# A change to a kernel

A Trainium2 kernel in Tile. Each change is traced through the code before it is run; then its result is given, and at the end why.

## The inputs

From the reference program:

~~~python
D_MODEL = 1024
BATCH = 1
SEQ = 1024
DEPTH = 2
DEC_BATCH = 8
DEC_SEQ = 1
PAST_LEN = 1024
PAGE_SIZE = 128
N_META = 16
N_A = DEPTH // 2
N_B = DEPTH - N_A
POOL_WINDOWS = (2, 4, 8, 16)
N_POOL_GROUPS = len(POOL_WINDOWS)
POOL_GC = D_MODEL // N_POOL_GROUPS
MAX_POOL = max(POOL_WINDOWS)
POOL_STATE = MAX_POOL - 1
HEAD_DIM = 64
N_HEADS = D_MODEL // HEAD_DIM
N_KV_HEADS = 4
GROUP = N_HEADS // N_KV_HEADS
KV_DIM = N_KV_HEADS * HEAD_DIM
WINDOW = 128
BLOCK = 128
ATTN_SCALE = HEAD_DIM ** -0.5
D_FF = 2816
CONV_W = 3
ALPHA = (2.0 * DEPTH) ** 0.25
BETA = (8.0 * DEPTH) ** -0.25
LN_EPS = 1e-5
NEG = -1e30
kernel_name = "yoco_pool_swa_sink_convffn_step"
_drawn_inputs = setup_inputs
def setup_inputs(seed: int = 0) -> dict:
    key = jax.random.key(seed)
    ks = jax.random.split(key, 26)
    nrm = jax.random.normal
    f32 = jnp.float32
    kv_col_scale = jnp.concatenate([jnp.ones((KV_DIM,), f32), jnp.full((KV_DIM,), BETA, f32)])
    return {
        "x_prompt": nrm(ks[0], (BATCH, SEQ, D_MODEL), f32),
        "x_sample": nrm(ks[1], (DEC_BATCH, DEC_SEQ, D_MODEL), f32),
        "state_pool": nrm(ks[2], (N_A, DEC_BATCH, POOL_STATE, D_MODEL), f32),
        "state_conv": nrm(ks[3], (DEPTH, DEC_BATCH, CONV_W - 1, D_FF), f32),
        "state_k_win": nrm(ks[4], (DEC_BATCH, WINDOW, N_KV_HEADS, HEAD_DIM), f32),
        "state_v_win": nrm(ks[5], (DEC_BATCH, WINDOW, N_KV_HEADS, HEAD_DIM), f32),
        "meta_tokens": nrm(ks[6], (N_META, D_MODEL), f32),
        "pool_w": nrm(ks[7], (N_A, N_POOL_GROUPS, POOL_GC, POOL_GC), f32) * (POOL_GC ** -0.5) * BETA,
        "pool_scale": 1.0 + 0.1 * nrm(ks[8], (N_A, D_MODEL), f32),
        "w_kv": nrm(ks[9], (D_MODEL, 2 * KV_DIM), f32) * (D_MODEL ** -0.5) * kv_col_scale,
        "b_kv": 0.02 * nrm(ks[10], (2 * KV_DIM,), f32),
        "attn_w_q": nrm(ks[11], (N_B, D_MODEL, N_HEADS * HEAD_DIM), f32) * (D_MODEL ** -0.5),
        "attn_b_q": 0.02 * nrm(ks[12], (N_B, N_HEADS * HEAD_DIM), f32),
        "attn_sinks": 0.5 * nrm(ks[13], (N_B, N_HEADS), f32),
        "attn_w_o": nrm(ks[14], (N_B, N_HEADS * HEAD_DIM, D_MODEL), f32) * ((N_HEADS * HEAD_DIM) ** -0.5) * BETA,
        "attn_b_o": 0.02 * nrm(ks[15], (N_B, D_MODEL), f32),
        "ffn_w_in": nrm(ks[16], (DEPTH, D_MODEL, 2 * D_FF), f32) * (D_MODEL ** -0.5),
        "ffn_conv_w": nrm(ks[17], (DEPTH, CONV_W, D_FF), f32) * (CONV_W ** -0.5),
        "ffn_conv_b": 0.02 * nrm(ks[18], (DEPTH, D_FF), f32),
        "ffn_w_out": nrm(ks[19], (DEPTH, D_FF, D_MODEL), f32) * (D_FF ** -0.5) * BETA,
        "ln_mix_g": 1.0 + 0.05 * nrm(ks[20], (DEPTH, D_MODEL), f32),
        "ln_mix_b": 0.02 * nrm(ks[21], (DEPTH, D_MODEL), f32),
        "ln_ffn_g": 1.0 + 0.05 * nrm(ks[22], (DEPTH, D_MODEL), f32),
        "ln_ffn_b": 0.02 * nrm(ks[23], (DEPTH, D_MODEL), f32),
    }
def setup_inputs(seed=0):
    import zlib
    import numpy as np
    out = dict(_drawn_inputs(seed))
    spreads = {}
    factors = {'meta_tokens': 4.21,
     'attn_b_q': 64.0,
     'attn_sinks': 41.341,
     'attn_b_o': 3.982,
     'ffn_conv_b': 8.0}
    for name, (base, spread) in spreads.items():
        noise = np.random.default_rng([zlib.crc32(name.encode()), seed]).standard_normal(out[name].shape)
        drawn = base * np.exp(spread * noise) if base else spread * noise
        out[name] = __import__('jax').numpy.asarray(drawn.astype(out[name].dtype))
    for name, factor in factors.items():
        out[name] = (out[name] * factor).astype(out[name].dtype)
    return out
~~~

## The kernel

This version passes the check below.

~~~python
from contextlib import ExitStack, nullcontext
import concourse.bass as bass
import concourse.tile as tile
from concourse import mybir
from concourse._compat import with_exitstack
F32 = mybir.dt.float32
F32R = mybir.dt.float32r
AF = mybir.ActivationFunctionType
ALU = mybir.AluOpType
AX = mybir.AxisListType
P = 128
D = 1024
KT = D // P
SEQ = 1024
NMETA = 16
NS = 8
DFF = 2816
NF = DFF // P
ALPHA = 2.0 ** 0.5
EPS = 1e-5
NEG = -1e30
WINDOWS = (2, 4, 8, 16)
HALO = 16
CH = (2, 3, 3)
NCH = len(CH)
BLK0 = [sum(CH[:i]) for i in range(NCH)]
WP = [n * P for n in CH]
LEAD = [NMETA + NS] + [0] * (NCH - 1)
WX = [WP[i] + LEAD[i] for i in range(NCH)]
MOFF = NMETA - 2
NV = NS + 2
C_PSC = 0
C_LN = C_PSC + 8
C_CV = C_LN + 64
C_BQ = C_CV + 2 * 4 * NF
C_BK = C_BQ + 8
C_BO = C_BK + 2
NCOL = C_BO + 8
C_XS = 0
C_IC = C_XS + 8 * NS
C_SP = C_IC + 4 * NMETA
NCOL0 = C_SP + 4 * NS * 3
def r32(ap):
    return ap.bitcast(F32)
@with_exitstack
def trunk_kernel(ctx: ExitStack, tc: tile.TileContext, ins: dict, outs: dict):
    nc = tc.nc
    pool = ctx.enter_context(tc.tile_pool(name="sb", bufs=1))
    psum = ctx.enter_context(tc.tile_pool(name="ps", bufs=1, space=bass.MemoryType.PSUM))
    def bank(name, tag="mm"):
        return psum.tile([P, 512], F32, tag=tag, bufs=6 if tag == "mm" else 2, name=name)
    def tmp(shape, name, dt=F32):
        return pool.tile(shape, dt, tag="tmp", bufs=8, name=name)
    def ltmp(shape, name, dt=F32):
        return pool.tile(shape, dt, tag="lt", bufs=5, name=name)
    def tiny(shape, name):
        return pool.tile(shape, F32, tag="tiny", bufs=6, name=name)
    def hslot(shape, name, dt=F32R):
        return pool.tile(shape, dt, tag="h", bufs=12, name=name)
    cols = pool.tile([P, NCOL], F32, name="cols")
    ident = pool.tile([P, P], F32, name="ident")
    mask = pool.tile([P, 2, 256], F32, name="mask")
    nsink = pool.tile([P, 16], F32, name="nsink")
    sinkv = pool.tile([P, 2], F32, name="sinkv")
    ones = pool.tile([P, P], F32R, name="ones")
    epsc = pool.tile([P, 1], F32, name="epsc")
    cr = pool.tile([P, NF, NCH, 2], F32, name="carry")
    gs = pool.tile([P, NF, NS], F32, name="gs")
    pre = pool.tile([P, NF, NS], F32, name="pre")
    kb0 = pool.tile([P, 2, NMETA + NS], F32, name="kb0")
    q32 = pool.tile([P, 8, NV], F32, name="q32")
    def xh_tile(c, m, name, dt=F32R):
        return pool.tile([P, WX[c]], dt, tag=f"xh{c}_{m}", name=f"{name}{c}_{m}")
    xh = [[xh_tile(c, m, "xh") for m in range(KT)] for c in range(NCH)]
    xl = [pool.tile([P, KT, WX[c]], F32R, name=f"xl{c}") for c in range(NCH)]
    def col(i):
        return cols[:, i:i + 1]
    def load_w(src, name, tag="w", pieces=1, w=None):
        raw = pool.tile([P, 1024], F32, tag="raw", bufs=2, name=f"raw_{name}")
        nc.sync.dma_start(raw, src)
        if w is None:
            w = pool.tile([P, 2, 1024], F32R, tag=tag, bufs={"w": 4, "wo": 2}.get(tag, 1), name=f"w_{name}")
        n = 1024 // pieces
        for i in range(pieces):
            s = slice(i * n, (i + 1) * n)
            nc.scalar.copy(w[:, 0, s], raw[:, s])
            nc.gpsimd.tensor_tensor(w[:, 1, s], raw[:, s], r32(w[:, 0, s]), ALU.subtract)
        return w
    halves = tc.dram_tile([4, P, 2, 1024], F32, name="halves")
    def split_ahead():
        srcs = [ins["wk"][i] for i in range(2)] + [ins["wv"][:, 1024 * i:1024 * (i + 1)] for i in range(2)]
        for i, src in enumerate(srcs):
            for a, e in ((0, 384), (384, 768), (768, 1024)):
                lo = ltmp([P, e - a], f"sl{i}_{a}", F32R)
                nc.sync.dma_start(r32(lo), src[:, a:e])
                hi = ltmp([P, e - a], f"sh{i}_{a}", F32R)
                nc.scalar.copy(hi, r32(lo))
                nc.gpsimd.tensor_tensor(lo, r32(lo), r32(hi), ALU.subtract)
                nc.sync.dma_start(halves[i][:, 0, a:e], r32(hi))
                nc.sync.dma_start(halves[i][:, 1, a:e], r32(lo))
                yield
    def load_halves(i, name):
        w = pool.tile([P, 2, 1024], F32R, tag="w", bufs=4, name=f"w_{name}")
        nc.sync.dma_start(r32(w), halves[i])
        return w
    def mm3(out, wts, movs):
        n = len(wts)
        for k in range(n):
            (wh, wl), (mh, ml) = wts[k], movs[k]
            nc.tensor.matmul(out, lhsT=wh, rhs=mh, start=(k == 0), stop=False)
            nc.tensor.matmul(out, lhsT=wh, rhs=ml, start=False, stop=False)
            nc.tensor.matmul(out, lhsT=wl, rhs=mh, start=False, stop=(k == n - 1))
    def wparts(w, nk=KT):
        return [(w[:, 0, k * P:(k + 1) * P], w[:, 1, k * P:(k + 1) * P]) for k in range(nk)]
    def xparts(c, c0, c1):
        return [(xh[c][k][:, c0:c1], xl[c][:, k, c0:c1]) for k in range(KT)]
    def colsum(parts, W, name, on_pe, own=False, split=False, pairs=False, step=KT):
        ps = bank(f"ps_{name}", "ln")[:, :W]
        if on_pe:
            n = KT // 2 if pairs else KT
            for k in range(n):
                if pairs:
                    t = hslot([P, W], f"pr{k}_{name}", F32)
                    (nc.gpsimd if k < n // 2 else nc.vector).tensor_tensor(t, parts(2 * k), parts(2 * k + 1), ALU.add)
                else:
                    t = parts(k)
                nc.tensor.matmul(ps, lhsT=r32(ones), rhs=t, start=(k == 0), stop=(k == n - 1))
            return ps
        s = [None, None]
        for m in range(0, KT, 2):
            i = m // 2 % 2
            a, b = parts(m), parts(m + 1)
            eng = nc.vector if split and i else nc.gpsimd
            if s[i] is None:
                s[i] = a if own else ltmp([P, W], f"s{i}_{name}")
                eng.tensor_tensor(s[i], a, b, ALU.add)
            else:
                eng.tensor_tensor(s[i], s[i], a, ALU.add)
                eng.tensor_tensor(s[i], s[i], b, ALU.add)
            if (m + 2) % step == 0 and m + 2 < KT:
                yield
        s, s1 = s
        nc.gpsimd.tensor_tensor(s, s, s1, ALU.add)
        sh = ltmp([P, W], f"sh_{name}", F32R)
        sl = ltmp([P, W], f"sl_{name}", F32R)
        nc.scalar.copy(sh, s)
        nc.vector.tensor_tensor(sl, s, r32(sh), ALU.subtract)
        nc.tensor.matmul(ps, lhsT=ones, rhs=sh, start=True, stop=False)
        nc.tensor.matmul(ps, lhsT=ones, rhs=sl, start=False, stop=True)
        return ps
    def exp_tables():
        tc.keep_in_program_order(nc.scalar.preload_act_table_set("natural_log_exp_and_others"))
    marks = []
    def layer_norm(*args, **kw):
        for _ in ln_steps(*args, **kw):
            pass
    def ln_steps(z, W, lni, c, xo, name, out=None, on_pe=False, on_pool=(), lnexp=False, split=False, fin=False):
        again = isinstance(z, list)
        if not again:
            zt, z = z, [z[:, m, :] for m in range(KT)]
        mu = yield from colsum(lambda m: z[m], W, "mu" + name, on_pe, split=split, pairs=fin)
        yield
        def sq(m):
            zm = z[m]
            d = nc.vector.tensor_tensor(zm, zm, mu, ALU.subtract)
            if m == KT - 1:
                marks.append(d.ins)
            t = (hslot if fin else ltmp)([P, W], f"sq_{name}_{m}", F32)
            nc.scalar.activation(t, zm, AF.Square)
            return t
        var = yield from colsum(sq, W, "var" + name, on_pe, own=True, split=split, step=2 if again else KT)
        yield
        rstd = ltmp([P, W], f"rstd_{name}")
        if lnexp:
            nc.scalar.activation(rstd, var, AF.Ln, bias=epsc)
            nc.scalar.activation(rstd, rstd, AF.Exp, scale=-0.5)
        else:
            nc.scalar.activation(rstd, var, AF.Sqrt, bias=epsc)
            nc.vector.reciprocal(rstd, rstd)
        yield
        for m in range(KT):
            g, b = col(C_LN + 16 * lni + m), col(C_LN + 16 * lni + 8 + m)
            zm = z[m]
            y = ltmp([P, W], f"y_{name}_{m}") if again else zm
            if m in on_pool:
                nc.gpsimd.tensor_tensor(y, zm, rstd, ALU.mult)
                zm = y
                if again:
                    xh[c][m] = xh_tile(c, m, "xa")
                if fin:
                    nc.gpsimd.tensor_scalar(zm, zm, g, b, ALU.mult, ALU.add)
                else:
                    nc.scalar.activation(zm, zm, AF.Identity, bias=b, scale=g)
                if out is None:
                    h, l = xh[c][m][:, xo:xo + W], xl[c][:, m, xo:xo + W]
                    nc.scalar.copy(h, zm)
                    nc.gpsimd.tensor_tensor(l, zm, r32(h), ALU.subtract)
            else:
                nc.vector.scalar_tensor_tensor(y, zm, g, rstd, ALU.mult, ALU.mult)
                zm = y
                if again:
                    xh[c][m] = xh_tile(c, m, "xa")
                if out is not None:
                    nc.scalar.activation(zm, zm, AF.Identity, bias=b)
                else:
                    h, l = xh[c][m][:, xo:xo + W], xl[c][:, m, xo:xo + W]
                    nc.scalar.activation(h, zm, AF.Identity, bias=b)
                    nc.vector.scalar_tensor_tensor(l, zm, b, r32(h), ALU.add, ALU.subtract)
            if m % 2 == 1:
                if out is not None:
                    nc.sync.dma_start(out[:, m - 1:m + 1, :], zt[:, m - 1:m + 1, :])
                yield
    def acc_tile(c, W, name):
        return pool.tile([P, KT, W], F32, tag=f"acc{c}", name=name)
    def pool_raw(c, g):
        Wr = HALO + WP[c]
        r0 = NMETA + BLK0[c] * P
        raw = pool.tile([P, 2, Wr], F32, tag="wo" if g == 3 else "raw", bufs=2, name=f"praw{c}_{g}")
        nc.sync.dma_start(raw, ins["xq"][:, 2 * g:2 * g + 2, r0:r0 + Wr])
        return raw
    W0 = HALO + NMETA + WP[0]
    raw0 = pool.tile([P, KT, W0], F32, tag="acc1", name="raw0")
    pw = [hslot([P, 2, 2, P], f"pw{g}", F32) for g in range(4)]
    cols0 = ltmp([P, NCOL0], "cols0")
    spt = tmp([P, 4, NS, 15], "spt")
    for k0, k1 in ((0, 2), (6, 8)):
        nc.sync.dma_start(raw0[:, k0:k1], ins["xq"][:, k0:k1, :W0])
        if k0 == 0:
            nc.sync.dma_start(cols0, ins["cols0"])
            nc.sync.dma_start(pw[0], ins["pw"][:, :512])
            nc.sync.dma_start(pw[1], ins["pw"][:, 512:1024])
    nc.sync.dma_start(cols, ins["cols"])
    nc.sync.dma_start(raw0[:, 2:6], ins["xq"][:, 2:6, :W0])
    nc.sync.dma_start(spt, ins["sp"])
    nc.sync.dma_start(pw[2], ins["pw"][:, 1024:1536])
    nc.sync.dma_start(pw[3], ins["pw"][:, 1536:])
    xst = cols0[:, C_XS:C_XS + 8 * NS].rearrange("p (k s) -> p k s", s=NS)
    invc = cols0[:, C_IC:C_IC + 4 * NMETA].rearrange("p (g t) -> p g t", g=4)
    spl = cols0[:, C_SP:C_SP + 12 * NS].rearrange("p (k s r) -> p k s r", s=NS, r=3)
    nc.vector.memset(r32(ones), 1.0 / D)
    nc.vector.memset(epsc, EPS)
    def pool_chunk(c):
        W = WX[c]
        z = acc_tile(c, W, f"zp{c}")
        Ws = WP[c] + (NMETA if c == 0 else 0)
        p0 = HALO + Ws - WP[c]
        if c == 0:
            dsm = ltmp([P, KT, NS], "dsm")
        raws, curs, last = {}, {}, {}
        def sums(g):
            raws[g] = raw0[:, 2 * g:2 * g + 2, :] if c == 0 else pool_raw(c, g)
            for kk in range(2):
                k = 2 * g + kk
                mk = hslot if c and g == 3 else tmp
                bufs = [mk([P, HALO + Ws], f"pt{i}_{c}_{k}", F32) for i in range(1 if g == 0 else 2)]
                cur, sh, lo, i = raws[g][:, kk, :], 1, 0, 0
                while sh < WINDOWS[g]:
                    lo += sh
                    eng = nc.gpsimd if g == 3 or sh == 4 else nc.vector
                    eng.tensor_tensor(bufs[i][:, lo:], cur[:, lo:], cur[:, lo - sh:HALO + Ws - sh], ALU.add)
                    cur, sh, i = bufs[i], sh * 2, 1 - i
                curs[k] = cur
        def rest(g):
            w, raw = WINDOWS[g], raws[g]
            dt = hslot([P, 2, W], f"pd{c}_{g}", F32)
            ks = slice(2 * g, 2 * g + 2)
            for kk in range(2):
                x, cur = raw[:, kk, :], curs[2 * g + kk]
                if c == 0:
                    nc.vector.tensor_tensor(dt[:, kk, :NMETA], cur[:, HALO:HALO + NMETA], invc[:, g, :], ALU.mult)
                    nc.vector.tensor_tensor(dt[:, kk, :NMETA], dt[:, kk, :NMETA], x[:, HALO:HALO + NMETA], ALU.subtract)
                last[g] = nc.vector.scalar_tensor_tensor(dt[:, kk, LEAD[c]:], cur[:, p0:], 1.0 / w, x[:, p0:], ALU.mult, ALU.subtract).ins
            if c == 0:
                if w == 2:
                    nc.vector.tensor_tensor(dsm[:, ks], spl[:, ks, :, 2], xst[:, ks], ALU.add)
                else:
                    st = spl[:, ks] if g == 1 else spt[:, 2 * g - 4:2 * g - 2, :, 16 - w:]
                    nc.vector.tensor_reduce(dsm[:, ks], st, AX.X, ALU.add)
                    nc.vector.tensor_tensor(dsm[:, ks], dsm[:, ks], xst[:, ks], ALU.add)
                nc.vector.scalar_tensor_tensor(dt[:, :, NMETA:NMETA + NS], dsm[:, ks], 1.0 / w, xst[:, ks], ALU.mult, ALU.subtract)
            yield
            nc.scalar.mul(z[:, ks, LEAD[c]:], raw[:, :, p0:], ALPHA)
            if c == 0:
                nc.scalar.mul(z[:, ks, :NMETA], raw[:, :, HALO:HALO + NMETA], ALPHA)
                nc.scalar.mul(z[:, ks, NMETA:NMETA + NS], xst[:, ks], ALPHA)
            for e in range(2):
                m = 2 * g + e
                ps = bank(f"pp{c}_{m}")[:, :W]
                for kk in range(2):
                    nc.tensor.matmul(ps, lhsT=pw[g][:, kk, e, :], rhs=dt[:, kk, :], start=(kk == 0), stop=(kk == 1))
                nc.vector.scalar_tensor_tensor(z[:, m, :], ps, col(C_PSC + m), z[:, m, :], ALU.mult, ALU.add)
        sums(3)
        for g in range(4):
            with tc.issue_after(last[g - 1]) if c == 0 and g else nullcontext():
                if g < 3:
                    sums(g)
                r = rest(g)
                next(r)
            next(r, 0)
        return z
    def cvc(L, j, f):
        return C_CV + (L * 4 + j) * NF + f
    def ffn_pre(L):
        st = pool.tile([P, NF, 2, NS], F32, tag="tmp", bufs=8, name=f"st{L}")
        nc.sync.dma_start(st, ins["sc"][L])
        def bc(j):
            return cols[:, cvc(L, j, 0):cvc(L, j, 0) + NF].rearrange("p (f o) -> p f o", o=1).broadcast_to([P, NF, NS])
        nc.gpsimd.tensor_tensor(pre, st[:, :, 0, :], bc(0), ALU.mult)
        nc.gpsimd.tensor_tensor(pre, pre, bc(3), ALU.add)
        nc.gpsimd.tensor_tensor(st[:, :, 1, :], st[:, :, 1, :], bc(1), ALU.mult)
        nc.gpsimd.tensor_tensor(pre, pre, st[:, :, 1, :], ALU.add)
    silu = []
    def ffn(L, first_w):
        gx0 = [0 if L == 0 or c else MOFF for c in range(NCH)]
        ux0 = [0 if L == 0 or c else NMETA for c in range(NCH)]
        lead = [WX[c] - ux0[c] - WP[c] for c in range(NCH)]
        UW = [WX[c] - ux0[c] for c in range(NCH)]
        wg, wu = first_w
        hts, wos, acc = {}, {}, {}
        def ffn1(f, c, wg, wu):
            W, WG, n = UW[c], WX[c] - gx0[c], WP[c]
            pg = bank(f"pg{L}_{f}_{c}")[:, :WG]
            mm3(pg, wparts(wg), xparts(c, gx0[c], WX[c]))
            pu = bank(f"pu{L}_{f}_{c}")[:, :W]
            mm3(pu, wparts(wu), xparts(c, ux0[c], WX[c]))
            w0, w1, w2, b = (col(cvc(L, j, f)) for j in range(4))
            ct = tmp([P, W], f"c{L}_{f}_{c}")
            if c == 0 and L == 0:
                ns = NMETA + n
                g = tmp([P, 2 + ns], f"g{L}_{f}_{c}")
                nc.gpsimd.memset(g[:, 0:2], 0.0)
                nc.scalar.copy(g[:, 2:2 + NMETA], pg[:, :NMETA])
                nc.scalar.copy(gs[:, f, :], pg[:, NMETA:NMETA + NS])
                nc.scalar.copy(g[:, 2 + NMETA:], pg[:, NMETA + NS:])
                t1 = tmp([P, ns], f"t{L}_{f}_{c}")
                nc.gpsimd.tensor_scalar(t1, g[:, 0:ns], w0, b, ALU.mult, ALU.add)
                nc.vector.scalar_tensor_tensor(t1, g[:, 1:1 + ns], w1, t1, ALU.mult, ALU.add)
                nc.vector.scalar_tensor_tensor(ct[:, :NMETA], g[:, 2:2 + NMETA], w2, t1[:, :NMETA], ALU.mult, ALU.add)
                nc.vector.scalar_tensor_tensor(ct[:, NMETA + NS:], g[:, 2 + NMETA:], w2, t1[:, NMETA:], ALU.mult, ALU.add)
            else:
                ns = n
                g = tmp([P, 2 + n], f"g{L}_{f}_{c}")
                if c == 0:
                    nc.scalar.copy(g[:, 0:2], pg[:, 0:2])
                    nc.scalar.copy(gs[:, f, :], pg[:, 2:2 + NS])
                else:
                    nc.gpsimd.tensor_copy(g[:, 0:2], cr[:, f, c - 1, :])
                nc.scalar.copy(g[:, 2:], pg[:, WG - n:])
                cc = ct[:, lead[c]:]
                nc.gpsimd.tensor_scalar(cc, g[:, 0:n], w0, b, ALU.mult, ALU.add)
                nc.vector.scalar_tensor_tensor(cc, g[:, 1:1 + n], w1, cc, ALU.mult, ALU.add)
                nc.vector.scalar_tensor_tensor(cc, g[:, 2:], w2, cc, ALU.mult, ALU.add)
            nc.gpsimd.tensor_copy(cr[:, f, c, :], g[:, ns:ns + 2])
            if c == 0:
                nc.vector.scalar_tensor_tensor(ct[:, lead[0] - NS:lead[0]], gs[:, f, :], w2, pre[:, f, :], ALU.mult, ALU.add)
            silu.append(nc.scalar.activation(ct, ct, AF.Silu).ins)
            nc.vector.tensor_tensor(ct, ct, pu, ALU.mult)
            ht = hslot([P, 2, W], f"h{L}_{f}_{c}")
            nc.scalar.copy(ht[:, 0, :], ct)
            nc.vector.tensor_tensor(ht[:, 1, :], ct, r32(ht[:, 0, :]), ALU.subtract)
            hts[f, c] = ht
        def ffn2(gi, c):
            fs = (2 * gi, 2 * gi + 1)
            W = UW[c]
            if gi == 0:
                acc[c] = acc_tile(c, W, f"acc{L}_{c}")
            for m in range(KT):
                ps = bank(f"po{L}_{gi}_{c}_{m}")[:, :W]
                wts = [(wos[f][:, 0, m * P:(m + 1) * P], wos[f][:, 1, m * P:(m + 1) * P]) for f in fs]
                mm3(ps, wts, [(hts[f, c][:, 0, :], hts[f, c][:, 1, :]) for f in fs])
                a = acc[c][:, m, :]
                if gi == 0:
                    h, l = r32(xh[c][m][:, ux0[c]:]), r32(xl[c][:, m, ux0[c]:])
                    nc.vector.scalar_tensor_tensor(a, h, ALPHA, ps, ALU.mult, ALU.add)
                    nc.vector.scalar_tensor_tensor(a, l, ALPHA, a, ALU.mult, ALU.add)
                else:
                    nc.vector.tensor_tensor(a, a, ps, ALU.add)
        def ffn2_last(gi, c):
            f0, f1 = 2 * gi, 2 * gi + 1
            W, n, done = UW[c], 4, {}
            def part(m, f, start):
                if start:
                    done[m] = bank(f"po{L}_{gi}_{c}_{m}")[:, :W]
                ms = slice(m * P, (m + 1) * P)
                ht = hts[f, c]
                for i, (s, t) in enumerate(((0, 0), (0, 1), (1, 0))):
                    nc.tensor.matmul(done[m], lhsT=wos[f][:, s, ms], rhs=ht[:, t, :], start=(start and i == 0), stop=(not start and i == 2))
            for m in range(n):
                part(m, f0, True)
            for m in range(KT):
                if m >= n:
                    part(m, f0, True)
                part(m, f1, False)
                nc.vector.tensor_tensor(acc[c][:, m, :], acc[c][:, m, :], done[m], ALU.add)
        def ffn_ln(c):
            o0 = 0 if c == 0 else NS + BLK0[c] * P
            fin = L == 1 and c == NCH - 1
            return ln_steps(acc[c], UW[c], 2 * L + 1, c, ux0[c], f"f{L}{c}", out=outs["yT"][:, :, o0:o0 + UW[c]] if L == 1 else None,
                            on_pe=fin, on_pool=() if fin else (6, 7), lnexp=c >= NCH - 2, split=True, fin=fin)
        def load_wo(f, tag="wo"):
            wos[f] = load_w(ins["wout"][L, f], f"wo{L}_{f}", tag)
        def load_in(f, tag="w"):
            return load_w(ins["win"][L, f], f"g{L}_{f}", tag), load_w(ins["win"][L, NF + f], f"u{L}_{f}", tag)
        win = {0: first_w, 1: load_in(1), 2: load_in(2, "wo")}
        for c in range(NCH):
            for f in range(3):
                ffn1(f, c, *win[f])
        win[3] = load_in(3)
        load_wo(0)
        load_wo(1)
        gi = 0
        ahead = split_ahead() if L == 0 else iter(())
        for f in range(3, NF - 2):
            win[f + 1] = load_in(f + 1)
            for c in range(NCH):
                ffn1(f, c, *win[f])
                if c == 1 and f > 4:
                    with tc.issue_after(silu[-1]):
                        next(ahead, 0)
            if f == 3 or f % 2 == 0:
                for c in range(NCH):
                    ffn2(gi, c)
                gi += 1
                load_wo(2 * gi)
                load_wo(2 * gi + 1)
        win[NF - 1] = load_in(NF - 1)
        lns = []
        for c in range(NCH):
            ffn1(NF - 2, c, *win[NF - 2])
            if c == 0:
                for cc in range(NCH):
                    ffn2(gi, cc)
                load_wo(NF - 2)
                load_wo(NF - 1)
            ffn1(NF - 1, c, *win[NF - 1])
            if c == NCH - 1:
                exp_tables()
                for _ in lns[0]:
                    if L == 1:
                        break
            ffn2_last(gi + 1, c)
            lns = lns + [ffn_ln(c)]
            if c == NCH - 2:
                for _ in range(2):
                    next(lns[-1])
            else:
                if L == 1 and c == NCH - 1:
                    next(lns[1])
                    next(lns[1])
                    with tc.issue_after(marks[-1]):
                        for _ in lns[0]:
                            pass
                for _ in lns[-1]:
                    pass
                lns = []
        nc.sync.dma_start(outs["ncp"][L], cr[:, :, NCH - 1, :])
        nc.sync.dma_start(outs["ncs"][L], gs)
    first = None
    exp_tables()
    for c in range(NCH):
        z = pool_chunk(c)
        layer_norm(z, WX[c], 0, c, 0, f"m0{c}", on_pe=(c < 2), on_pool=(6, 7), lnexp=True)
        if c == 1:
            first = (load_w(ins["win"][0, 0], "g0_0"), load_w(ins["win"][0, NF], "u0_0"))
            ffn_pre(0)
    for t, n in ((ident, "ident"), (mask, "mask"), (nsink, "sinkb")):
        nc.sync.dma_start(t, ins[n])
    nc.sync.dma_start(sinkv[:80], ins["sinkv"])
    nc.gpsimd.tensor_scalar(nsink, nsink, -1.0, None, ALU.mult)
    ffn(0, first)
    nc.sync.dma_start(outs["npp"], ins["xtail"])
    nc.sync.dma_start(outs["nps"][:, :14 * D], ins["spn"][:, D:])
    nc.sync.dma_start(outs["nps"][:, 14 * D:], ins["xsn"])
    nc.sync.dma_start(outs["nco"], ins["sco"])
    nc.sync.dma_start(outs["kold"], ins["kn"][:, 256:])
    nc.sync.dma_start(outs["vold"], ins["vn"][:, 256:])
    KS = [pool.tile([P, 2, 9 * P], F32R, tag="wo", bufs=2, name=f"KS{c}") for c in range(2)]
    V0 = pool.tile([P, 1 + CH[0], 2, 256], F32R, tag="acc0", name="V0")
    V1 = pool.tile([P, 8 - CH[0], 2, 256], F32R, tag="acc2", name="V1")
    def vblk(b):
        return V0[:, b] if b <= CH[0] else V1[:, b - 1 - CH[0]]
    bvb = hslot([P, 256], "bvb", F32)
    nc.sync.dma_start(bvb, ins["bv"])
    wk = [load_halves(i, f"wk{i}") for i in range(2)]
    wv = [load_halves(2 + i, f"wv{i}") for i in range(2)]
    for i in range(2):
        nc.gpsimd.memset(r32(KS[i][:, :, :P]), 0.0)
    nc.gpsimd.memset(r32(V0[:, 0]), 0.0)
    def proj_k(c, i):
        ps = bank(f"pk{c}_{i}")[:, :WX[c]]
        mm3(ps, wparts(wk[i]), xparts(c, 0, WX[c]))
        b = col(C_BK + i)
        if c == 0:
            n0 = LEAD[0]
            nc.scalar.activation(kb0[:, i, :n0], ps[:, :n0], AF.Identity, bias=b)
        d0 = P + BLK0[c] * P
        segs = [(LEAD[c], WX[c], d0)] + ([(0, LEAD[0], 0)] if c == 0 else [])
        for a, e, o in segs:
            for hf in range(2):
                rs, os_ = slice(64 * hf, 64 * hf + 64), slice(64 - 64 * hf, 128 - 64 * hf)
                hi = KS[i][rs, hf, o:o + e - a]
                nc.scalar.activation(hi, ps[rs, a:e], AF.Identity, bias=b[rs])
                nc.vector.scalar_tensor_tensor(KS[i][os_, hf, o:o + e - a], ps[rs, a:e], b[rs], r32(hi), ALU.add, ALU.subtract)
        if c == NCH - 1:
            kt = tmp([P, P], f"kout{i}")
            nc.scalar.activation(kt, ps[:, WX[c] - P:], AF.Identity, bias=b)
            nc.sync.dma_start(outs["kp"][:, i, :], kt)
    vb0 = ltmp([P, 256], "vb0")
    def proj_v(c):
        blks = ([(0, 0, LEAD[0])] if c == 0 else []) + [(1 + BLK0[c] + j, LEAD[c] + j * P, P) for j in range(CH[c])]
        for bi, x0, M in blks:
            ps = bank(f"pv{bi}")
            n = 0
            for k in range(KT):
                w = wv[k // 4]
                ws = slice((k % 4) * 256, (k % 4 + 1) * 256)
                for xx, s in ((xh[c][k], 0), (xl[c][:, k], 0), (xh[c][k], 1)):
                    nc.tensor.matmul(ps[:M, :256], lhsT=xx[:, x0:x0 + M], rhs=w[:, s, ws], start=(n == 0), stop=(n == 3 * KT - 1))
                    n += 1
            v = vb0 if bi == 0 else tmp([P, 256], f"v{bi}")
            vt = vblk(bi)
            nc.vector.tensor_tensor(v[:M], ps[:M, :256], bvb[:M], ALU.add)
            nc.scalar.copy(vt[:M, 0, :], v[:M])
            nc.vector.tensor_tensor(vt[:M, 1, :], v[:M], r32(vt[:M, 0, :]), ALU.subtract)
            if bi == 8:
                nc.sync.dma_start(outs["vp"], v)
            yield
    O = {}
    class Q:
        def __init__(self, c, t, w):
            self.c, self.t, self.x0 = c, t, (MOFF if c == 0 else 0)
            self.W, self.n, self.done = WX[c] - self.x0, WP[c], 0
            self.ps = bank(f"pq{c}_{t}")[:, :self.W]
            self.q1 = hslot([P, 2, self.n], f"q1_{c}_{t}")
            self.q2 = hslot([P, 2, self.n], f"q2_{c}_{t}")
            self.w = w
        def slice(self, upto):
            mv = xparts(self.c, self.x0, WX[self.c])
            wt = wparts(self.w)
            for n in range(self.done, upto):
                k, i = divmod(n, 3)
                nc.tensor.matmul(self.ps, lhsT=wt[k][i // 2], rhs=mv[k][i % 2], start=(n == 0), stop=(n == 3 * KT - 1))
            self.done = upto
            if upto == 3 * KT:
                self.finish()
        def finish(self):
            ps, t = self.ps, self.t
            b = col(C_BQ + t)
            if self.c == 0:
                nc.scalar.activation(q32[:, t, :], ps[:, :NV], AF.Identity, bias=b)
            pq = ps[:, self.W - self.n:]
            for i in range(2):
                rs, os_ = slice(64 * i, 64 * i + 64), slice(64 - 64 * i, 128 - 64 * i)
                hi = self.q1[rs, i, :]
                nc.scalar.activation(hi, pq[rs], AF.Identity, bias=b[rs])
                nc.sync.dma_start(r32(self.q2[os_, i, :]), r32(hi))
            for i in range(2):
                rs, os_ = slice(64 * i, 64 * i + 64), slice(64 - 64 * i, 128 - 64 * i)
                hi, lo = self.q1[rs, i, :], self.q2[rs, i, :]
                nc.vector.scalar_tensor_tensor(lo, pq[rs], b[rs], r32(hi), ALU.add, ALU.subtract)
                nc.sync.dma_start(r32(self.q1[os_, i, :]), r32(lo))
    def att_s(u, q):
        c, t, j = u
        ps = bank(f"s{c}_{t}_{j}")
        e = tmp([P, 2, 257], f"e{c}_{t}_{j}")
        mx = tiny([P, 2, 2], f"mx{c}_{t}_{j}")
        kb = BLK0[c] + j
        for i in range(2):
            o = ps[:, 256 * i:256 * i + 256]
            kk = KS[t // 4][:, i, kb * P:kb * P + 256]
            nc.tensor.matmul(o, lhsT=q.q1[:, i, j * P:(j + 1) * P], rhs=kk, start=True, stop=False)
            nc.tensor.matmul(o, lhsT=q.q2[:, i, j * P:(j + 1) * P], rhs=kk, start=False, stop=True)
        ns = nsink[:, 2 * t:2 * t + 2]
        nc.gpsimd.tensor_copy(e[:, :, 256], ns)
        for i in range(2):
            nc.vector.tensor_tensor_reduce(e[:, i, :256], ps[:, 256 * i:256 * i + 256], mask[:, 0 if kb == 0 else 1, :], -0.125,
                                           ns[:, i:i + 1], ALU.add, ALU.min, mx[:, 0, i:i + 1])
            nc.scalar.activation(e[:, i, :], e[:, i, :], AF.Exp, bias=mx[:, 0, i:i + 1], scale=-1.0, accum_out=mx[:, 1, i:i + 1])
        nc.vector.reciprocal(mx[:, 1, :], mx[:, 1, :])
        for i in range(2):
            nc.vector.tensor_scalar(e[:, i, :256], e[:, i, :256], mx[:, 1, i:i + 1], None, ALU.mult)
        return e
    def att_t(u, e):
        c, t, j = u
        tp = bank(f"tp{c}_{t}_{j}")
        for k in range(2):
            for i in range(2):
                nc.tensor.transpose(out=tp[:, k * 256 + i * P:k * 256 + (i + 1) * P], in_=e[:, i, k * P:(k + 1) * P], identity=ident)
        ph, pl = (ring[:, k, :] for k in next(slots))
        nc.scalar.copy(ph, tp)
        nc.vector.tensor_tensor(pl, tp, r32(ph), ALU.subtract)
        return ph, pl
    def att_v(u, ph, pl):
        c, t, j = u
        kb = BLK0[c] + j
        vs = slice((t // 4) * P, (t // 4 + 1) * P)
        if j == 0:
            O[c, t] = hslot([P, 2, WP[c] + (NV if c == 0 else 0)], f"o{c}_{t}")
        o = O[c, t]
        av = bank(f"av{c}_{t}_{j}")[:, :256]
        n = 0
        for k in range(2):
            V = vblk(kb + k)
            for s, p_ in ((0, ph), (0, pl), (1, ph)):
                nc.tensor.matmul(av, lhsT=V[:, s, vs], rhs=p_[:, k * 256:(k + 1) * 256], start=(n == 0), stop=(n == 5))
                n += 1
        a = (NV if c == 0 else 0) + j * P
        parts = [(slice(64 * i, 64 * i + 64), av[64 * i:64 * i + 64, i * P:(i + 1) * P]) for i in range(2)]
        for rs, src in parts:
            nc.scalar.copy(o[rs, 0, a:a + P], src)
        for rs, src in parts:
            nc.vector.tensor_tensor(o[rs, 1, a:a + P], src, r32(o[rs, 0, a:a + P]), ALU.subtract)
    def load_state(i):
        kv = pool.tile([P, 2, NS, P], F32, tag="w", bufs=4, name=f"kv{i}")
        nc.sync.dma_start(kv[:, 0], ins["kst"][i])
        nc.sync.dma_start(kv[:, 1], ins["vst"][i])
        nc.gpsimd.tensor_copy(kv[:, 0, :, 0], kb0[:, i, NMETA:NMETA + NS])
        nc.sync.dma_start(kv[0:1, 1, :, :], vb0[NMETA:NMETA + NS, i * P:(i + 1) * P])
        return kv
    def att_virtual(i, kv):
        NR = NV * 8
        kst, vst = kv[:, 0], kv[:, 1]
        qb = tmp([P, NV, 8], f"qb{i}")
        nc.gpsimd.memset(qb, 0.0)
        for hf in range(2):
            rs = slice(64 * hf, 64 * hf + 64)
            nc.vector.tensor_copy(qb[rs, :, 4 * hf:4 * hf + 4], q32[rs, 4 * i:4 * i + 4, :].rearrange("p g v -> p v g"))
        yield
        ps = bank(f"vs{i}")
        vmask = tmp([P, P], f"vmask{i}")
        nc.sync.dma_start(vmask[:NR], ins["vmask"])
        nc.tensor.matmul(ps[:NMETA, :16], lhsT=kb0[:, i, :NMETA], rhs=qb[:, :2, :], start=True, stop=True)
        for v in range(2, NV):
            nc.tensor.matmul(ps[:, v * 8:v * 8 + 8], lhsT=kst[:, v - 2, :], rhs=qb[:, v, :], start=True, stop=True)
        st = tmp([P, NR], f"vst{i}")
        nc.gpsimd.memset(st[:, :16], 0.0)
        nc.vector.tensor_copy(st[:NMETA, :16], ps[:NMETA, :16])
        nc.vector.tensor_copy(st[:, 16:], ps[:, 16:NR])
        yield
        tp = bank(f"vt{i}")
        nc.tensor.transpose(out=tp[:NR, :P], in_=st, identity=ident)
        e = tmp([P, P], f"ve{i}")
        mx = tiny([P, 4], f"vm{i}")
        sk = sinkv[:NR, i:i + 1]
        nc.vector.tensor_tensor_reduce(e[:NR], tp[:NR, :P], vmask[:NR], 0.125, sk, ALU.add, ALU.max, mx[:NR, 0:1])
        nc.gpsimd.tensor_scalar(mx[:NR, 1:2], mx[:NR, 0:1], -1.0, None, ALU.mult)
        nc.scalar.activation(e[:NR], e[:NR], AF.Exp, bias=mx[:NR, 1:2], accum_out=mx[:NR, 2:3])
        nc.scalar.activation(mx[:NR, 3:4], sk, AF.Exp, bias=mx[:NR, 1:2])
        nc.gpsimd.tensor_tensor(mx[:NR, 2:3], mx[:NR, 2:3], mx[:NR, 3:4], ALU.add)
        nc.vector.reciprocal(mx[:NR, 2:3], mx[:NR, 2:3])
        nc.vector.tensor_scalar(e[:NR], e[:NR], mx[:NR, 2:3], None, ALU.mult)
        yield
        tp2 = bank(f"vt2{i}")
        nc.tensor.transpose(out=tp2[:, :NR], in_=e[:NR], identity=ident[:NR, :NR])
        pt = tmp([P, NR], f"vp{i}")
        nc.vector.tensor_copy(pt, tp2[:, :NR])
        yield
        av = bank(f"vav{i}")
        nc.tensor.matmul(av[:, :16], lhsT=vb0[:NMETA, i * P:(i + 1) * P], rhs=pt[:NMETA, :16], start=True, stop=True)
        for v in range(2, NV):
            nc.tensor.matmul(av[:, v * 8:v * 8 + 8], lhsT=vst[:, v - 2, :], rhs=pt[:, v * 8:v * 8 + 8], start=True, stop=True)
        avr = av[:, :NR].rearrange("p (v g) -> p v g", g=8)
        for g in range(4):
            for hf in range(2):
                rs = slice(64 * hf, 64 * hf + 64)
                o = O[0, 4 * i + g]
                nc.scalar.copy(o[rs, 0, :NV], avr[rs, :, 4 * hf + g])
                nc.vector.tensor_tensor(o[rs, 1, :NV], avr[rs, :, 4 * hf + g], r32(o[rs, 0, :NV]), ALU.subtract)
    def o_weights(c, half, mp):
        return load_w(ins["wo"][half, mp], f"wo_{c}_{half}_{mp}", pieces=2)
    def o_piece(c, half, m, w, z):
        x0 = MOFF if c == 0 else 0
        W = WX[c] - x0
        ps = bank(f"pz{c}_{half}_{m}", "ln")[:, :W]
        o = (m % 2) * 512
        wts = [(w[:, 0, o + k * P:o + (k + 1) * P], w[:, 1, o + k * P:o + (k + 1) * P]) for k in range(4)]
        mm3(ps, wts, [(O[c, 4 * half + t][:, 0, :], O[c, 4 * half + t][:, 1, :]) for t in range(4)])
        if half == 0:
            y = tmp([P, W], f"zx{c}_{m}")
            nc.scalar.activation(y, r32(xh[c][m][:, x0:]), AF.Identity, bias=col(C_BO + m), scale=ALPHA)
            nc.vector.scalar_tensor_tensor(y, r32(xl[c][:, m, x0:]), ALPHA, y, ALU.mult, ALU.add)
            z.append(xh_tile(c, m, "z", F32)[:, :W])
            nc.vector.tensor_tensor(z[m], y, ps, ALU.add)
        else:
            nc.vector.tensor_tensor(z[m], z[m], ps, ALU.add)
    def later_kv():
        for _ in proj_v(1):
            pass
        yield
        for i in range(2):
            proj_k(2, i)
            yield
        for _ in proj_v(2):
            yield
    for i in range(2):
        proj_k(0, i)
    for _ in proj_v(0):
        pass
    for i in range(2):
        proj_k(1, i)
    heads = [(c, t) for c in range(NCH) for t in range(8)]
    ring = pool.tile([P, 6, 512], F32R, tag="acc1", name="ring")
    slots = iter([(k, k + 1) for _ in range(64) for k in (4, 0, 2)])
    early = ring[:, :4, :].rearrange("p (a b) c -> p a (b c)", a=2)
    wq = {0: load_w(ins["wq"][0], "wq0", pieces=2, w=early)}
    qs = {heads[0]: Q(0, 0, wq[0])}
    qs[heads[0]].slice(24)
    fill = later_kv()
    next(fill)
    nc.sync.dma_start(outs["knew"], kb0[:, :, NMETA:NMETA + NS])
    nc.sync.dma_start(outs["vnew"], vb0[NMETA:NMETA + NS, :])
    exp_tables()
    LAG_T, LAG_V = 3, 5
    units = [(c, t, j) for c, t in heads for j in range(CH[c])]
    es, pts, side, jobs = {}, {}, [], []
    for c in range(NCH):
        base = units.index((c, 0, 0))
        jobs += [(base + 6 * CH[c] + 2 + m, c, 0, m) for m in range(KT)]
        jobs += [(base + 8 * CH[c] + LAG_V + 3 * m // 2, c, 1, m) for m in range(KT)]
    wo, za, lns = {}, {}, []
    def want_wo(i):
        if i < len(jobs) and jobs[i][1:] not in wo:
            _, c, half, m = jobs[i]
            w = o_weights(c, half, m // 2)
            wo[c, half, m], wo[c, half, m + 1] = w, w
    def run_job(i):
        _, c, half, m = jobs[i]
        if (half, m) == (0, 0):
            za[c] = []
        o_piece(c, half, m, wo[c, half, m], za[c])
        if (half, m) == (1, KT - 1):
            lns.append(ln_steps(za[c], WX[c] - (MOFF if c == 0 else 0), 2, c, MOFF if c == 0 else 0, f"m1{c}", lnexp=True, on_pool=(1, 3, 5, 7)))
    ji = 0
    for n in range(len(units) + LAG_V + 1):
        if n < len(units):
            c, t, j = units[n]
            h = heads.index((c, t))
            if h + 1 < len(heads):
                nc_, nt_ = heads[h + 1]
                if j == 0:
                    wq[h + 1] = load_w(ins["wq"][nt_], f"wq{h + 1}", pieces=2, w=early if h == 0 else None)
                    qs[nc_, nt_] = Q(nc_, nt_, wq[h + 1])
                if c == 0 and j == 0 and t in (3, 5):
                    kv = load_state(t // 4)
                qs[nc_, nt_].slice(24 * (j + 1) // CH[c])
            if c == 0 and j == 0 and t in (3, 7):
                side.append((n, att_virtual(t // 4, kv)))
            es[n] = att_s(units[n], qs[c, t])
        if 0 <= n - LAG_T < len(units):
            pts[n - LAG_T] = att_t(units[n - LAG_T], es.pop(n - LAG_T))
        if 0 <= n - LAG_V < len(units):
            att_v(units[n - LAG_V], *pts.pop(n - LAG_V))
        next(fill, 0)
        if n % 3 == 0:
            for g in lns:
                next(g, 0)
        for n0, g in list(side):
            if (n - n0 < 3 or n - n0 >= LAG_V + 1) and next(g, 0) == 0:
                side.remove((n0, g))
        if ji < len(jobs) and n >= jobs[ji][0] - 3:
            want_wo(ji)
        if ji < len(jobs) and n >= jobs[ji][0]:
            want_wo(ji + 1)
            want_wo(ji + 2)
            run_job(ji)
            ji += 1
    first = None
    while ji < len(jobs):
        want_wo(ji)
        want_wo(ji + 2)
        if ji == len(jobs) - 4:
            first = (load_w(ins["win"][1, 0], "g1_0"), load_w(ins["win"][1, NF], "u1_0"))
        run_job(ji)
        ji += 1
    for g in lns:
        for _ in g:
            pass
    ffn_pre(1)
    ffn(1, first)
_OUTS = {
    "yT": (P, KT, NS + SEQ), "npp": (15, D), "nps": (NS, 15 * D), "ncp": (2, P, NF, 2), "ncs": (2, P, NF, NS),
    "nco": (2 * NS, DFF), "kold": (NS, 127 * 256), "vold": (NS, 127 * 256), "kp": (P, 2, P), "vp": (P, 256),
    "knew": (P, 2, NS), "vnew": (NS, 256),
}
def _lay_out(inputs):
    import numpy as np
    a = {k: np.asarray(v) for k, v in inputs.items()}
    f = np.float32
    o = {}
    def fm(x):
        return x.T.reshape(-1, P, x.shape[0]).transpose(1, 0, 2)
    xp, xs, meta = a["x_prompt"][0], a["x_sample"][:, 0], a["meta_tokens"]
    o["xq"] = fm(np.concatenate([np.zeros((HALO, D), f), meta, xp], 0))
    sp = a["state_pool"][0]
    spf = sp.reshape(NS, 15, KT, P).transpose(3, 2, 0, 1)
    o["sp"] = spf[:, 4:]
    o["spn"] = sp.reshape(NS, 15 * D)
    o["xsn"] = xs
    o["xtail"] = xp[-15:]
    o["sc"] = a["state_conv"].reshape(2, NS, 2, NF, P).transpose(0, 4, 3, 2, 1)
    o["sco"] = a["state_conv"][:, :, 1].reshape(2 * NS, DFF)
    o["kst"] = a["state_k_win"].transpose(2, 3, 0, 1).reshape(2, P, NS, P)
    o["vst"] = a["state_v_win"].reshape(NS, P, 2, P).transpose(2, 1, 0, 3)
    o["kn"] = a["state_k_win"].reshape(NS, P * 256)
    o["vn"] = a["state_v_win"].reshape(NS, P * 256)
    o["pw"] = a["pool_w"][0].reshape(4, 2, P, 256).transpose(2, 0, 1, 3).reshape(P, 2048)
    wkv = a["w_kv"]
    o["wk"] = wkv[:, :256].reshape(KT, P, 2, P).transpose(2, 1, 0, 3).reshape(2, P, 1024)
    o["wv"] = wkv[:, 256:].reshape(KT, P, 256).transpose(1, 0, 2).reshape(P, 2048)
    wq = a["attn_w_q"][0].reshape(KT, P, 2, 2, 4, 64)
    o["wq"] = wq.transpose(2, 4, 1, 0, 3, 5).reshape(8, P, 1024)
    wo = a["attn_w_o"][0].reshape(2, 2, 4, 64, KT, P)
    wo = wo.transpose(0, 4, 1, 3, 2, 5).reshape(2, 4, 2, P, 4, P)
    o["wo"] = wo.transpose(0, 1, 3, 2, 4, 5).reshape(2, 4, P, 1024)
    o["win"] = a["ffn_w_in"].reshape(2, KT, P, 2 * NF, P).transpose(0, 3, 2, 1, 4).reshape(2, 2 * NF, P, 1024)
    o["wout"] = a["ffn_w_out"].reshape(2, NF, P, 1024)
    bq = a["attn_b_q"][0].reshape(2, 2, 4, 64).transpose(1, 3, 0, 2).reshape(P, 8)
    def pc(v):
        return v.reshape(-1, P).T
    parts = [pc(a["pool_scale"][0])]
    for L in range(2):
        parts += [pc(a["ln_mix_g"][L]), pc(a["ln_mix_b"][L]), pc(a["ln_ffn_g"][L]), pc(a["ln_ffn_b"][L])]
    for L in range(2):
        parts += [pc(a["ffn_conv_w"][L, j]) for j in range(3)] + [pc(a["ffn_conv_b"][L])]
    parts += [bq, pc(a["b_kv"][:256]), pc(a["attn_b_o"][0])]
    o["cols"] = np.concatenate(parts, 1)
    o["bv"] = np.broadcast_to(a["b_kv"][256:], (P, 256))
    sk = a["attn_sinks"][0].reshape(2, 2, 4)
    o["sinkb"] = np.broadcast_to(sk.transpose(0, 2, 1).reshape(16), (P, 16))
    o["sinkv"] = np.broadcast_to(sk.reshape(2, 8).T[None], (NV, 8, 2)).reshape(NV * 8, 2)
    i, j = np.arange(P)[:, None], np.arange(P)[None, :]
    cur = j <= i
    first = (j < NMETA) & (j - NMETA > i - P)
    m = np.stack([np.concatenate([first, cur], 1), np.concatenate([j > i, cur], 1)], 1)
    o["mask"] = np.where(m, f(0), f(NEG))
    vm = np.ones((NV, 8, P), bool)
    vm[0] = np.arange(P) < NMETA - 1
    vm[1] = np.arange(P) < NMETA
    o["vmask"] = np.where(vm.reshape(NV * 8, P), f(0), f(NEG))
    t = np.arange(NMETA) + 1
    invc = np.broadcast_to(np.stack([f(1) / np.minimum(w, t).astype(f) for w in WINDOWS]).reshape(1, -1), (P, 4 * NMETA))
    o["cols0"] = np.concatenate([fm(xs).reshape(P, -1), invc, spf[:, :4, :, 12:].reshape(P, -1)], 1)
    o["ident"] = np.eye(P, dtype=f)
    return {k: np.ascontiguousarray(v) for k, v in o.items()}
def kernel(**inputs):
    import numpy as np
    import concourse.bacc as _bacc
    from concourse.bass_utils import run_bass_kernel_spmd as _run
    nc = _bacc.Bacc("TRN2", target_bir_lowering=False, num_devices=1, dynamic_dma_scratch_size=1024)
    arrays = _lay_out(inputs)
    ins = {k: nc.dram_tensor(f"in_{k}", v.shape, F32, kind="ExternalInput").ap() for k, v in arrays.items()}
    outs = {k: nc.dram_tensor(f"out_{k}", s, F32, kind="ExternalOutput").ap() for k, s in _OUTS.items()}
    with tile.TileContext(nc, schedule_with_timeline_sim=True) as tc:
        trunk_kernel(tc, ins, outs)
    res = _run(nc, [{f"in_{k}": v for k, v in arrays.items()}], core_ids=[0]).results[0]
    r = {k: res[f"out_{k}"] for k in _OUTS}
    y = r["yT"].transpose(2, 1, 0).reshape(NS + SEQ, D)
    ncp = r["ncp"].transpose(0, 3, 2, 1).reshape(2, 1, 2, DFF)
    ncn = r["ncs"].transpose(0, 3, 2, 1).reshape(2, NS, 1, DFF)
    nco = r["nco"].reshape(2, NS, 1, DFF)
    kp = r["kp"].transpose(2, 1, 0).reshape(1, P, 4, 64)
    vp = r["vp"].reshape(1, P, 4, 64)
    knew = r["knew"].transpose(2, 1, 0).reshape(NS, 1, 4, 64)
    vnew = r["vnew"].reshape(NS, 1, 4, 64)
    return (
        np.ascontiguousarray(y[NS:].reshape(1, SEQ, D)), np.ascontiguousarray(y[:NS].reshape(NS, 1, D)),
        r["npp"].reshape(1, 1, 15, D), r["nps"].reshape(1, NS, 15, D),
        np.ascontiguousarray(ncp), np.concatenate([nco, ncn], 2),
        np.ascontiguousarray(kp), vp,
        np.concatenate([r["kold"].reshape(NS, 127, 4, 64), knew], 1),
        np.concatenate([r["vold"].reshape(NS, 127, 4, 64), vnew], 1),
    )
~~~

## The check

Each version is built for the chip and then run in the instruction-level simulator with its race detector on. The run must end, and the outputs must be finite and agree with the reference within bounds. A version can fail by a data race, a semaphore race, a deadlock, NaN or inf, wrong values, a read of memory that it has not written, or a refusal by the build. The simulator fills memory that was never written with NaN and refuses most reads of bytes that still belong to an earlier tile. Tile gives a tile its slot at its first write; tiles of one tag take their slots in the order in which the code first writes them, while other ready work may be reordered; a deadlock over slots is found when the kernel is built.

## Change 1, to the kernel above

~~~diff
--- before.py
+++ after.py
@@ -86,9 +86,10 @@
             nc.scalar.copy(w[:, 0, s], raw[:, s])
             nc.gpsimd.tensor_tensor(w[:, 1, s], raw[:, s], r32(w[:, 0, s]), ALU.subtract)
         return w
-    halves = tc.dram_tile([4, P, 2, 1024], F32, name="halves")
+    halves = tc.dram_tile([12, P, 2, 1024], F32, name="halves")
     def split_ahead():
         srcs = [ins["wk"][i] for i in range(2)] + [ins["wv"][:, 1024 * i:1024 * (i + 1)] for i in range(2)]
+        srcs += [ins["wo"][i // 4, i % 4] for i in range(8)]
         for i, src in enumerate(srcs):
             for a, e in ((0, 384), (384, 768), (768, 1024)):
                 lo = ltmp([P, e - a], f"sl{i}_{a}", F32R)
@@ -117,9 +118,11 @@
     def colsum(parts, W, name, on_pe, own=False, split=False, pairs=False, step=KT):
         ps = bank(f"ps_{name}", "ln")[:, :W]
         if on_pe:
-            n = KT // 2 if pairs else KT
+            n = KT // 2 + 1 if pairs else KT
             for k in range(n):
-                if pairs:
+                if pairs and k >= n - 2:
+                    t = parts(KT - n + k)
+                elif pairs:
                     t = hslot([P, W], f"pr{k}_{name}", F32)
                     (nc.gpsimd if k < n // 2 else nc.vector).tensor_tensor(t, parts(2 * k), parts(2 * k + 1), ALU.add)
                 else:
@@ -414,7 +417,7 @@
             win[f + 1] = load_in(f + 1)
             for c in range(NCH):
                 ffn1(f, c, *win[f])
-                if c == 1 and f > 4:
+                if c and f > 3:
                     with tc.issue_after(silu[-1]):
                         next(ahead, 0)
             if f == 3 or f % 2 == 0:
@@ -439,8 +442,15 @@
                     if L == 1:
                         break
             ffn2_last(gi + 1, c)
+            if c == 1:
+                for _ in ln0:
+                    pass
             lns = lns + [ffn_ln(c)]
-            if c == NCH - 2:
+            if c == 0:
+                ln0 = lns.pop()
+                for _ in range(3):
+                    next(ln0)
+            elif c == NCH - 2:
                 for _ in range(2):
                     next(lns[-1])
             else:
@@ -667,6 +677,8 @@
                 nc.scalar.copy(o[rs, 0, :NV], avr[rs, :, 4 * hf + g])
                 nc.vector.tensor_tensor(o[rs, 1, :NV], avr[rs, :, 4 * hf + g], r32(o[rs, 0, :NV]), ALU.subtract)
     def o_weights(c, half, mp):
+        if c == NCH - 1:
+            return load_halves(4 + 4 * half + mp, f"wo_{c}_{half}_{mp}")
         return load_w(ins["wo"][half, mp], f"wo_{c}_{half}_{mp}", pieces=2)
     def o_piece(c, half, m, w, z):
         x0 = MOFF if c == 0 else 0
@@ -715,8 +727,8 @@
     es, pts, side, jobs = {}, {}, [], []
     for c in range(NCH):
         base = units.index((c, 0, 0))
-        jobs += [(base + 6 * CH[c] + 2 + m, c, 0, m) for m in range(KT)]
-        jobs += [(base + 8 * CH[c] + LAG_V + 3 * m // 2, c, 1, m) for m in range(KT)]
+        for half, at in ((0, base + 6 * CH[c] + 3), (1, base + 8 * CH[c] + LAG_V)):
+            jobs += [(at + m, c, half, m) for m in range(KT)]
     wo, za, lns = {}, {}, []
     def want_wo(i):
         if i < len(jobs) and jobs[i][1:] not in wo:
~~~

### Trace

1. The hunks in order.
- `halves` grows from 4 to 12 entries, and `split_ahead` gets eight more sources from `wo`.
- `colsum` with `pairs` issues five matmuls instead of four.
- The guard around `next(ahead, 0)` becomes `if c and f > 3`.
- The layer norm of chunk 0 in `ffn` is taken out of `lns` as `ln0`, stepped three times, and drained after `ffn2_last` of chunk 1.
- `o_weights` for c = 2 reads `halves[4 + 4*half + mp]` into tag "w".
- The `jobs` start units change: half 0 begins one unit later, and half 1 advances by m instead of 3m//2.

2. Pairs in `colsum`. n = 8//2 + 1 = 5. For k = 0, 1, 2, `k >= n - 2` is false, so the pairs are (0,1), (2,3), (4,5). For k = 3 and 4, `parts(KT - n + k)` is `parts(6)` and `parts(7)`. Eight parts are each taken once. `start` falls on k = 0 and `stop` on k = 4. For the variance, `sq(6)` and `sq(7)` return F32 hslot tiles in SBUF, which are legal as rhs beside `r32(ones)`. Tag "h" has 12 slots, against eight squares and three pairs. `marks.append` still happens at m = 7. The sum is right.

3. Does `ln0` keep its steps? Chunk 0 of either layer has fin False and step = KT, so `colsum` yields nowhere inside. The first `next` ends after mu, the second after var, and the third after rstd (Sqrt, reciprocal, since lnexp is False for c = 0). What stays live is one "lt" tile, rstd, and `acc[0]`. Chunk 1's `ffn1` and `ffn2_last` take no "lt" tile. The rest of `ln0` takes none either, because `y = zm`. It is drained before `ffn_ln(1)` first steps. Both "ln" banks are released, since rstd has read var. No slot cycle arises from this.

4. Do `lns` indices still fit? At c = 0 `lns` is [ln0], popped to []. At c = 1 it is [ln1], with two steps. At c = 2 `lns[0]` is ln1, as in the old text, where the else branch drained ln0 and set `lns = []`. For L = 1, `lns[1]` is ln2 and `marks[-1]` is its mark. `ln0` at L = 0 writes xh[0] and xl[0] after `ffn1(NF - 1, 0)` and the `ffn2` of gi 0, so every reader is earlier in the code. This holds.

5. Job times. For c = 0, half 0 starts at 0 + 12 + 3 = 15 and runs m = 0..7 at n = 15..22. One job runs per n, so half 1 starts at 23 although its `at` is 21. O[0,3] gets its last `att_v` at n = 7 + 5 = 12. O[0,7] gets its last at 15 + 5 = 20. The virtual attention appended at n = 14 steps at 14, 15, 16, 20 and 21, so its writes to O[0,4..7] precede 23. For c = 1, half 0 is at 16 + 18 + 3 = 37..44 and half 1 starts at 16 + 24 + 5 = 45, while the last `att_v` is at unit 39 + 5 = 44. For c = 2, half 0 is at 61..68 and half 1 from 69; the last `att_v`, n = 68, is before it.

6. Can "h" jam when half 0 is one unit later? O[1,0] is first written at n = 21, while O[0,0..3] are read until n = 22. Live at that write: eight O tiles of chunk 0, plus q1 and q2 of (1,2), finished at n = 21. The two q tiles of (1,1) had their last read in `att_s` at n = 21, emitted before `att_v`. That is ten plus O[1,0], within 12. The next O tile comes at n = 24, after O[0,0..3] are released. No deadlock shows here.

7. `load_halves` for c = 2 takes tag "w" with four slots, where `load_w` took the same tag and shape, so that tag's slot use is unchanged. The dtype path `r32(w)` is that of wk and wv. `wo[half, mp]` is [P, 1024], matching `src[:, a:e]`. Index: `ins["wo"][i // 4, i % 4]` is srcs[4 + i], so entry 4 + 4*half + mp is the right matrix. The indices read are 4..11.

8. Who writes entries 4..11, and how far does the generator get? Each source gives three pieces, (0,384), (384,768) and (768,1024), each ended by `yield`. With 4 + 8 = 12 sources, 36 pieces are needed. The generator advances only at `next(ahead, 0)`, once per call, and one call emits one piece. The loop is `for f in range(3, NF - 2)`, with NF = 22, so f = 3..19. The guard `c and f > 3` passes f = 4..19 (16 values) and c = 1, 2. That is 16 × 2 = 32 calls. First trip: f = 4, c = 1 gives piece 0, source 0 columns 0:384. Middle: f = 12, c = 1 is call 17, piece 16, source 5 columns 384:768. Last: f = 19, c = 2 is call 32, piece 31, which is source 10 (31 = 3·10 + 1) columns 384:768.

9. Is the remainder drained later? `ahead` is local to `ffn`, and neither the NF - 2 / NF - 1 loop nor the lines after it touch it. In `ffn(1, ...)` it is `iter(())`. So pieces 32..35 are never emitted: `halves[10][:, :, 768:1024]` and all of `halves[11]`. The old guard gave 15 calls for 12 pieces, so it had slack; the new one is four short.

10. Are those bytes read? `want_wo` for c = 2, half 1, m = 4 calls `o_weights(2, 1, 2)`, which is `load_halves(10)`. Its `nc.sync.dma_start(r32(w), halves[i])` reads all 1024 columns of both planes. For m = 6, `load_halves(11)` reads a wholly unwritten entry. Nothing else writes `halves`. The values go into `o_piece(2, 1, 4..7)`: for odd m, `o = 512`, so columns 768:1024 of entry 10 serve m = 5 at k = 2, 3. From there they reach `z[5]`, `z[6]` and `z[7]`, then the layer norm of the last chunk. If the DMA read itself and everything after it were let through, the NaN fill would reach yT.

11. Weighing. The shortfall is certain on every schedule, and no build refusal, slot cycle or unordered access was found earlier. The layer norm deferral, the pair sum and the job times all close. The forecast is a read of DRAM that was never written, met first at the load of `halves[10]`. NaN in the outputs is the second reading of the same fault.

Verdict before the run: it reads memory that it has not written, or goes out of bounds (chance of passing: 3 in 100).

### Result

The version produced NaN or inf.

~~~text
NonfiniteError: halves_102 has 65536 nan elements, 25%
~~~

## Trying a fix

Steps 8 to 10 found it: 32 calls serve 36 pieces. One `halves` entry holds 128 × 2 × 1024 = 262144 elements; the message's 65536 nan elements, 25%, are 128 × 2 × 256, the missing columns 768:1024 of entry 10. Four more calls are needed.

~~~diff
--- before.py
+++ after.py
@@ -418,5 +418,5 @@
             for c in range(NCH):
                 ffn1(f, c, *win[f])
-                if c and f > 3:
+                if f > 3:
                     with tc.issue_after(silu[-1]):
                         next(ahead, 0)
~~~

With every chunk advancing the generator, f = 4..19 gives 16 × 3 = 48 calls; piece 35 comes at f = 15, c = 2, and later calls return the default 0. Entries 10 and 11 are then complete before the chunk 2 loads. Each piece takes two of five "lt" slots, and nothing else writes that tag in this loop. The remaining risk is a slot or ordering fault in the later stages that this NaN hid. Chance of passing: 88 in 100.

The patched version passed the check.

The run confirms the recount: with 48 calls all 36 pieces are stored before `load_halves` reads them, and no hidden fault showed; the patched version was not run on a chip. It cures the fault. It gives up the change's confinement of pieces to chunks 1 and 2. Draining `ahead` after the loop was another place, not tried; the job times and pair sum were not tested alone.

## Why change 1 failed

The deciding rule comes from the code, one piece per `next(ahead, 0)`, and from the check's statement that unwritten memory is NaN. A chip would meet the fault too, since by the code those bytes are never stored and whatever that memory held would serve as output weights.

The trace in hindsight. Steps 8 to 10 decided it, and the recount agrees, including "four short" and the old guard's 15 calls. The check reported the unwritten bytes as NaN in `halves` itself, where the verdict named a read of unwritten memory and step 11 kept NaN only "in the outputs", as "the second reading of the same fault". The other changes (pair sum, deferred layer norm, job times) also stand in the patched version, which passed the check. Step 2 errs where it carries the pair sum over to the variance: only the `mu` call passes `pairs=fin`, while the `colsum(sq, ...)` call passes no `pairs`, so the variance still takes eight squares in eight matmuls. Its conclusion that the sum is right stands.

To carry over. When a change adds work to a generator that a loop drains one step at a time, count the yields needed against the calls the guard allows, and see whether anything drains the rest before the first read.
